# A change to a kernel

A Trainium2 kernel in Tile for eight cores. Each change is traced through the code before it is run; then its result is given, and at the end why.

## The inputs

From the reference program:

~~~python
D_MODEL = 1024
BATCH = 1
SEQ = 256
DEPTH = 2
D_MIX = D_MODEL
GLA_HEADS = 4
GLA_DV = D_MIX // 2 // GLA_HEADS
GLA_DK = GLA_DV // 2
GLA_RANK = 16
GLA_GATE_NORM = 16.0
HG_HEADS = 4
HG_DK = 128
HG_DV = D_MIX // 2 // HG_HEADS
CHUNK = 64
D_FF_DENSE = 2816
N_EXPERTS = 8
TOP_K = 2
D_FF_EXPERT = 3584
PLE_DIM = 256
EPS = 1e-6
HEAD_EPS = 1e-5
F_MIN = 1e-6
GLA_QK = GLA_HEADS * GLA_DK
GLA_V = GLA_HEADS * GLA_DV
HG_K = HG_HEADS * HG_DK
HG_V = HG_HEADS * HG_DV
IN_SPLIT_SIZES = (GLA_QK, GLA_QK, GLA_V, GLA_V, GLA_RANK, GLA_RANK,
                  HG_K, HG_K, HG_K, HG_V, HG_V)
D_IN_PROJ = sum(IN_SPLIT_SIZES)
kernel_name = "hybrid_gla_hgrn2_moe_bidir_encoder"
_drawn_inputs = setup_float32
def setup_float32(seed: int = 0) -> dict:
    key = jax.random.key(0)
    ks = jax.random.split(key, 24)
    f32 = jnp.float32
    def nrm(k, shape, fan_in):
        return jax.random.normal(k, shape, f32) * (fan_in ** -0.5)
    def gain(k, shape):
        return 1.0 + 0.05 * jax.random.normal(k, shape, f32)
    n_dense = (DEPTH + 1) // 2
    n_moe = DEPTH // 2
    return {
        "x": jax.random.normal(ks[0], (BATCH, SEQ, D_MODEL), f32),
        "p": jax.random.normal(ks[1], (DEPTH, BATCH, SEQ, PLE_DIM), f32),
        "w_in": nrm(ks[2], (DEPTH, D_MODEL, D_IN_PROJ), D_MODEL),
        "gla_wg2": nrm(ks[3], (DEPTH, 2, GLA_RANK, GLA_QK), GLA_RANK),
        "gla_bg": 0.1 * jax.random.normal(ks[4], (DEPTH, 2, GLA_QK), f32),
        "hg_lb_logits": jax.random.normal(ks[5], (DEPTH, 2, HG_K), f32),
        "gla_onorm": gain(ks[6], (DEPTH, GLA_DV)),
        "hg_onorm": gain(ks[7], (DEPTH, HG_DV)),
        "w_out": nrm(ks[8], (DEPTH, D_MIX, D_MODEL), D_MIX),
        "norm_mix": gain(ks[9], (DEPTH, D_MODEL)),
        "norm_ffn": gain(ks[10], (DEPTH, D_MODEL)),
        "w_dense_gate": nrm(ks[11], (n_dense, D_MODEL, D_FF_DENSE), D_MODEL),
        "w_dense_up": nrm(ks[12], (n_dense, D_MODEL, D_FF_DENSE), D_MODEL),
        "w_dense_down": nrm(ks[13], (n_dense, D_FF_DENSE, D_MODEL), D_FF_DENSE),
        "w_router": nrm(ks[14], (n_moe, D_MODEL, N_EXPERTS), D_MODEL),
        "w_exp_gate": nrm(ks[15], (n_moe, N_EXPERTS, D_MODEL, D_FF_EXPERT), D_MODEL),
        "w_exp_up": nrm(ks[16], (n_moe, N_EXPERTS, D_MODEL, D_FF_EXPERT), D_MODEL),
        "w_exp_down": nrm(ks[17], (n_moe, N_EXPERTS, D_FF_EXPERT, D_MODEL), D_FF_EXPERT),
        "w_ple_proj": nrm(ks[18], (DEPTH, PLE_DIM, D_MODEL), PLE_DIM),
        "w_ple_gate": nrm(ks[19], (DEPTH, D_MODEL, D_MODEL), D_MODEL),
        "norm_ple": gain(ks[20], (DEPTH, D_MODEL)),
        "norm_final": gain(ks[21], (D_MODEL,)),
    }
def setup_float32(seed=0):
    import zlib
    import numpy as np
    out = dict(_drawn_inputs(seed))
    spreads = {}
    factors = {}
    for name, (base, spread) in spreads.items():
        noise = np.random.default_rng([zlib.crc32(name.encode()), seed]).standard_normal(out[name].shape)
        drawn = base * np.exp(spread * noise) if base else spread * noise
        out[name] = __import__('jax').numpy.asarray(drawn.astype(out[name].dtype))
    for name, factor in factors.items():
        out[name] = (out[name] * factor).astype(out[name].dtype)
    return out
def setup_inputs():
    return {k: jnp.asarray(v).astype(jnp.bfloat16) for k, v in setup_float32(0).items()}
~~~

## The kernel

This version passes the check below. Parts that the changes do not touch are left out, as marked.

~~~python
import numpy as np
import concourse.bass as bass
from concourse import mybir
BF = mybir.dt.bfloat16
F32 = mybir.dt.float32
AF = mybir.ActivationFunctionType
ALU = mybir.AluOpType
EX = ("core_a", "core_b", "hbm")
GROUPS = [list(range(8))]
D = 1024
HALVES = (64, 32, 16, 8, 4)
def input_shard_spec():
    return {
        "w_dense_gate": (None, None, EX),
        "w_dense_up": (None, None, EX),
        "w_dense_down": (None, EX, None),
        "w_exp_gate": (None, EX, None, None),
        "w_exp_up": (None, EX, None, None),
        "w_exp_down": (None, EX, None, None),
    }
def _decay_consts():
    T = 256
    s = np.arange(T)[:, None]
    t = np.arange(T)[None, :]
    def level(h):
        a = (t // (2 * h)) * 2 * h
        up = t >= a + h
        return np.where(up, (s >= a + h) & (s <= t), (s > t) & (s <= a + h - 1)).astype(np.float32)
    def pair(h):
        return ((s // (2 * h) == t // (2 * h)) & (s % (2 * h) < h) & (t % (2 * h) >= h)).astype(np.float32)
    r = (t // 4) * 4 + 1
    diag = ((s > r) & (s <= t)).astype(np.float32) - ((s > t) & (s <= r)).astype(np.float32)
    lv = [level(h) for h in HALVES]
    m = [pair(h) for h in HALVES] + [((s // 4 == t // 4) & (s <= t)).astype(np.float32)]
    cross = level(128)
    out = []
    for d in range(2):
        f = (lambda a: a) if d == 0 else (lambda a: a[::-1, ::-1])
        lo = lambda a: f(a)[:128, :128]
        hi = lambda a: f(a)[128:, 128:]
        cols = [hi(cross), lo(-diag), lo(cross)] + [lo(a) for a in lv] + [lo(diag)]
        cols += [lo(a) for a in m]
        on = np.ones((128, 128), np.float32)
        on[:, 0] = d == 0
        on[:, 1] = d == 1
        cols += [on]
        out.append(np.concatenate(cols, axis=1))
    return np.stack(out)
def kernel(tc, ins, outs):
    import ml_dtypes
    nc = tc.nc
    out = outs[0]
    bf = ml_dtypes.bfloat16
    NPL = 16
    CAP = 88
    dcon = nc.inline_tensor(_decay_consts().astype(bf), name="decay_consts")
    eye = nc.inline_tensor(np.eye(128, dtype=np.float32).astype(bf), name="eye_const")
    tric = nc.inline_tensor(np.triu(np.ones((128, 128), np.float32), 1).astype(bf), name="tri_const")
    selc = nc.inline_tensor(np.repeat(np.eye(8, dtype=np.float32)[:, None, :], 128, axis=1).copy(), name="sel_const")
    pid = nc.sync.partition_id()
    head = pid // 2
    dirn = pid % 2
    with (
        tc.sbuf_pool(name="keep", bufs=1) as keep,
        tc.sbuf_pool(name="wts", bufs=1) as wp,
        tc.sbuf_pool(name="exps", bufs=4) as ep,
        tc.sbuf_pool(name="work", bufs=1) as wk,
        tc.sbuf_pool(name="work2", bufs=1) as wk2,
        tc.psum_pool(name="ps", bufs=1) as pp,
    ):
        nc.scalar.preload_act_table_set("natural_log_exp_and_others")
        jobs = []
        def dma(out, in_):
            jobs.append((out, in_))
        def cost(ap):
            n = 1
            for d in ap.shape:
                n *= d
            return n * 2 / 330e3 * (2 if ap.shape[-1] * 2 < 512 else 1)
        def issue(budget=1e9, after=None):
            while jobs and budget > 0.4:
                o, a = jobs.pop(0)
                budget -= cost(o)
                d = nc.sync.dma_start(out=o, in_=a)
                if after is not None:
                    tc.add_manual_dep(
                        d.ins, after.ins.name, mybir.DependencyInfo(mybir.DependencyClass.Sync, mybir.DependencyReason.DATA), reason="loads beside the exchange"
                    )
                    after = None
        sdma = nc.scalar.dma_start
        def yone():
            return pp.tile([128, 512], F32, name="y", tag="y", bufs=2)
        def one():
            return pp.tile([128, 512], F32, name="b", tag="b", bufs=6)
        recv_a = [keep.tile([128, 8, 2, 32], BF, name=f"recv_a{l}") for l in range(2)]
        recv_b = [keep.tile([128, 8, 32], BF, name=f"recv_b{l}") for l in range(2)]
        recv_v = keep.tile([128, 8, 8, 32], BF, name="recv_v")
        recv_p = [keep.tile([128, 8, 4, 32], BF, name=f"recv_p{h}") for h in range(2)]
        recv_u = keep.tile([128, 8, 8, 32], BF, name="recv_u")
        recv_f = recv_u[:].rearrange("p k r t -> p k (r t)")
        xt = wk2.tile([128, 2, 1024], BF, name="xt", tag="sm0")
        nc.sync.dma_start(out=xt[:, 0, :], in_=ins["x"][0, 0:128, :])
        sdma(out=xt[:, 1, :], in_=ins["x"][0, 128:256, :])
        def load_win(l):
            w = wp.tile([128, 8, 784], BF, name="win", tag="win")
            src = ins["w_in"][l].rearrange("(k p) c -> p k c", p=128)
            segs = [
                (0, 16, 1536 + dirn * 16),
                (144, 128, 2080 + head * 128 + dirn * 512),
                (16, 64, 256 + head * 64),
                (80, 64, head * 64),
                (272, 128, 1568 + head * 128),
                (656, 128, 1024 + head * 128 + dirn * 2592),
                (400, 128, 512 + head * 128),
                (528, 128, 3104 + head * 128),
            ]
            g2 = wp.tile([128, 64], BF, name="wg2", tag="wg2")
            for i, (o, n, c) in enumerate(segs):
                dma(out=w[:, :, o : o + n], in_=src[:, :, bass.ds(c, n)])
                if i == 1:
                    dma(out=g2[0:16, :], in_=ins["gla_wg2"][l, bass.ds(dirn, 1), :, bass.ds(head * 64, 64)].rearrange("o r c -> (o r) c"))
                    dma(out=g2[16:17, :], in_=ins["gla_bg"][l, bass.ds(dirn, 1), bass.ds(head * 64, 64)])
            return w, g2
        def load_square(name, l, tag):
            w = wp.tile([128, 8, 1024], BF, name=tag, tag=tag)
            src = ins[name][l].rearrange("(k p) c -> p k c", p=128)
            for i in range(8):
                dma(out=w[:, i, :], in_=src[:, i, :])
            return w
        def load_ple(l):
            pj = wp.tile([128, 2, 1024], BF, name="wplp", tag="wplp")
            dma(out=pj[:], in_=ins["w_ple_proj"][l].rearrange("(k p) c -> p k c", p=128))
            return load_square("w_ple_gate", l, "wple"), pj
        idn = keep.tile([128, 128], BF, name="idn")
        sdma(out=idn[:], in_=eye[:, :])
        rows = keep.tile([128, 128], BF, name="rows")
        wide = keep.tile([128, 512], BF, name="wide")
        nc.vector.memset(wide[:], 1.0)
        nc.vector.memset(rows[:], 0.0)
        sdma(out=rows[0:16, :], in_=ins["norm_mix"][:, :].rearrange("l (k c) -> (l k) c", c=128))
        win0 = load_win(0)
        dc = keep.tile([128, NPL, 128], BF, name="dc")
        jobs.insert(7, (dc[:], dcon[bass.ds(dirn, 1)].rearrange("o s (a t) -> (o s) a t", t=128)))
        issue()
        rdma = nc.gpsimd.dma_start
        r0 = 16
        for nm in ("norm_ffn", "norm_ple"):
            rdma(out=rows[r0 : r0 + 16, :], in_=ins[nm][:, :].rearrange("l (k c) -> (l k) c", c=128))
            r0 += 16
        rdma(out=rows[48:56, :], in_=ins["norm_final"][:].rearrange("(k c) -> k c", c=128))
        rdma(out=rows[56:58, :], in_=ins["gla_onorm"][:, :])
        rdma(out=rows[58:60, :], in_=ins["hg_onorm"][:, :])
        xown = wk.tile([32, 1024], BF, name="xown", tag="hid")
        dma(out=xown[:], in_=ins["x"][0, bass.ds(pid * 32, 32), :])
        pown = wk.tile([32, 2, 256], BF, name="pown", tag="st")
        dma(out=pown[:], in_=ins["p"][:, 0, bass.ds(pid * 32, 32), :].rearrange("l t c -> t l c"))
        lbrows = keep.tile([1, 2, 128], BF, name="lbrows")
        lbcols = keep.tile([2, 128], BF, name="lbcols")
        lsrc = ins["hg_lb_logits"][:, bass.ds(dirn, 1), bass.ds(head * 128, 128)]
        dma(out=lbcols[:], in_=lsrc.rearrange("l o c -> (l o) c"))
        dma(out=lbrows[:], in_=lsrc.rearrange("l o c -> o l c"))
        sel = keep.tile([128, 8], F32, name="sel")
        dma(out=sel[:], in_=selc[bass.ds(pid, 1)].rearrange("o p e -> (o p) e"))
        wr = keep.tile([128, 8, 8], BF, name="wr")
        dma(out=wr[:], in_=ins["w_router"][0].rearrange("(k p) e -> p k e", p=128))
        tri = keep.tile([128, 128], BF, name="tri")
        dma(out=tri[:], in_=tric[:, :])
        iot = keep.tile([128, 256], F32, name="iot")
        nc.gpsimd.iota(iot[:], [[1, 256]], base=0, channel_multiplier=0, allow_small_or_imprecise_dtypes=True)
        small = jobs[:]
        del jobs[:]
        wout0 = load_square("w_out", 0, "wout")
        for i, job in enumerate(small):
            jobs.insert(2 * i + 1, job)
        wdg = wp.tile([128, 8, 352], BF, name="wdg")
        dma(out=wdg[:], in_=ins["w_dense_gate"][0].rearrange("(k p) f -> p k f", p=128))
        wdu = wp.tile([128, 8, 352], BF, name="wdu")
        dma(out=wdu[:], in_=ins["w_dense_up"][0].rearrange("(k p) f -> p k f", p=128))
        wdd = wp.tile([128, 3, 1024], BF, name="wdd")
        dma(out=wdd[:, 0:2, :], in_=ins["w_dense_down"][0, 0:256, :].rearrange("(k p) c -> p k c", p=128))
        dma(out=wdd[0:96, 2, :], in_=ins["w_dense_down"][0, 256:352, :])
        last = jobs[-2:]
        del jobs[-2:]
        issue()
        jobs.extend(last)
        ones = keep.tile([128, 128], BF, name="ones")
        nc.vector.memset(ones[:], 1.0)
        zer = keep.tile([128, 128], BF, name="zer")
        nc.vector.memset(zer[:], 0.0)
        onesd = keep.tile([128, 128], BF, name="onesd")
        nc.vector.memset(onesd[:], 1.0 / 1024)
        onesv = keep.tile([128, 128], BF, name="onesv")
        nc.vector.memset(onesv[:], 1.0 / 128)
        epsD = keep.tile([128, 1], F32, name="epsD")
        nc.vector.memset(epsD[:], 1e-6)
        epsH = keep.tile([128, 1], F32, name="epsH")
        nc.vector.memset(epsH[:], 1e-5)
        vecs = keep.tile([128, 128], F32, name="vecs")
        mixw = keep.tile([128, 16], F32, name="mixw")
        def warm(n):
            p = one()
            for i in range(n):
                nc.tensor.matmul(p[:], onesd[:], wide[:], start=True, stop=True)
        def opened(p, n, parts=128):
            nc.tensor.matmul(p[0:parts, 0:n], zer[:, 0:parts], wide[:, 0:n], start=True, stop=False)
            return p
        nmix = lambda l, k: mixw[:, 8 * l + k : 8 * l + k + 1]
        nffn = lambda l: vecs[:, 16 + 8 * l : 24 + 8 * l]
        nple = lambda l: vecs[:, 32 + 8 * l : 40 + 8 * l]
        nfin = vecs[:, 48:56]
        def rstd_of(ps, eps, dst, scale=1.0):
            nc.scalar.activation(dst, ps, AF.Ln, bias=eps, scale=scale)
            nc.scalar.activation(dst, dst, AF.Exp, scale=-0.5)
        ss = wk.tile([128, 2], F32, name="ss")
        junk = wk.tile([128, 1024], BF, name="junk", tag="t2a")
        junk2 = wk2.tile([128, 1024], BF, name="junk2", tag="sm1")
        warm(9)
        pt = one()
        nc.tensor.matmul(pt[:, 0:16], rows[0:16, :], idn[0:16, 0:16], start=True, stop=True)
        nc.scalar.activation(junk[:], xt[:, 0, :], AF.Square, accum_out=ss[:, 0:1])
        nc.vector.tensor_tensor_reduce(junk2[:], xt[:, 1, :], xt[:, 1, :], 1.0, 0.0, ALU.mult, ALU.add, ss[:, 1:2])
        rs = wk.tile([128, 2], F32, name="rs")
        rstd_of(ss[:], epsD[:], rs[:], scale=1.0 / 1024)
        nc.vector.tensor_copy(mixw[:], pt[:, 0:16])
        xs = wk2.tile([128, 2, 1024], BF, name="xs", tag="sm1")
        for j in range(2):
            nc.vector.tensor_scalar(xs[:, j, :], xt[:, j, :], rs[:, j : j + 1], None, ALU.mult)
        uT = wk.tile([128, 8, 256], BF, name="uT", tag="t4b")
        for k in range(8):
            pt = one()
            for j in range(2):
                nc.tensor.matmul(pt[:, 128 * j : 128 * j + 128], xs[:, j, 128 * k : 128 * k + 128], idn[:], start=True, stop=True)
            if k % 2 == 0:
                nc.vector.tensor_scalar(uT[:, k, :], pt[:, 0:256], nmix(0, k), None, ALU.mult)
            else:
                nc.scalar.activation(uT[:, k, :], pt[:, 0:256], AF.Copy, scale=nmix(0, k))
        hres = keep.tile([128, 8, 32], F32, name="hres")
        hf = hres[:].rearrange("p k t -> p (k t)")
        pT = keep.tile([128, 2, 2, 32], BF, name="pT")
        lbc = keep.tile([128, 4], F32, name="lbc")
        lbt = keep.tile([128, 4, 128], F32, name="lbt")
        def own_tokens():
            pt = one()
            for k in range(8):
                nc.tensor.matmul(pt[:, 32 * k : 32 * k + 32], xown[:, 128 * k : 128 * k + 128], idn[0:32, 0:32], start=True, stop=True)
            nc.vector.tensor_copy(hf, pt[:, 0:256])
            pt = one()
            for l in range(2):
                for k in range(2):
                    c = 32 * (2 * l + k)
                    nc.tensor.matmul(pt[:, c : c + 32], pown[:, l, 128 * k : 128 * k + 128], idn[0:32, 0:32], start=True, stop=True)
            nc.scalar.copy(pT[:].rearrange("p a b t -> p (a b t)"), pt[:, 0:128])
        def lower_bounds():
            pt = one()
            nc.tensor.matmul(pt[:, 0:2], lbcols[:], idn[0:2, 0:2], start=True, stop=True)
            nc.vector.tensor_copy(lbc[:, 2:4], pt[:, 0:2])
            nc.vector.tensor_tensor(lbc[:, 0:1], lbc[:, 2:3], lbc[:, 3:4], ALU.subtract)
            nc.vector.tensor_scalar(lbc[:, 0:1], lbc[:, 0:1], 40.0, -40.0, ALU.min, ALU.max)
            nc.scalar.activation(lbc[:, 1:2], lbc[:, 0:1], AF.Exp)
            nc.vector.tensor_scalar(lbc[:, 2:3], lbc[:, 1:2], 1.0, None, ALU.add)
            nc.vector.reciprocal(lbc[:, 2:3], lbc[:, 2:3])
            nc.vector.tensor_tensor(lbc[:, 3:4], lbc[:, 1:2], lbc[:, 2:3], ALU.mult)
            pt = one()
            nc.tensor.matmul(pt[:, 0:256], ones[0:1, :], lbrows[:].rearrange("p a b -> p (a b)"), start=True, stop=True)
            nc.vector.tensor_copy(lbt[:, 0:2, :].rearrange("p a b -> p (a b)"), pt[:, 0:256])
            nc.vector.tensor_tensor(lbt[:, 0, :], lbt[:, 0, :], lbt[:, 1, :], ALU.subtract)
            nc.vector.tensor_scalar(lbt[:, 0, :], lbt[:, 0, :], 40.0, -40.0, ALU.min, ALU.max)
            nc.scalar.activation(lbt[:, 1, :], lbt[:, 0, :], AF.Exp)
            nc.vector.tensor_scalar(lbt[:, 2, :], lbt[:, 1, :], 1.0, None, ALU.add)
            nc.vector.reciprocal(lbt[:, 2, :], lbt[:, 2, :])
            nc.vector.tensor_tensor(lbt[:, 3, :], lbt[:, 1, :], lbt[:, 2, :], ALU.mult)
        def local_norm(wvec, dst):
            sq = wk2.tile([128, 8, 32], BF, name="sq")
            nc.vector.tensor_tensor(sq[:], hres[:], hres[:], ALU.mult)
            p = one()
            for k in range(8):
                nc.tensor.matmul(p[:, 0:32], onesd[:], sq[:, k, :], start=k == 0, stop=k == 7)
            rr = wk2.tile([128, 32], F32, name="rr")
            rstd_of(p[:, 0:32], epsD[:], rr[:])
            hw = wk2.tile([128, 8, 32], F32, name="hw")
            nc.gpsimd.tensor_tensor(hw[:], hres[:], wvec.unsqueeze(2).to_broadcast([128, 8, 32]), ALU.mult)
            for h in range(2):
                i = nc.vector.tensor_tensor(dst[:, 4 * h : 4 * h + 4], hw[:, 4 * h : 4 * h + 4], rr[:].unsqueeze(1).to_broadcast([128, 4, 32]), ALU.mult)
            return i
        def mixer(l, u, win, g2, wout):
            mm = nc.tensor.matmul
            as3 = lambda a: a.rearrange("p (s t) -> p s t", t=32)
            send_a = wk2.tile([128, 8, 2, 32], BF, name="send_a")
            send_b = wk2.tile([128, 8, 32], BF, name="send_b")
# ... lines 290 to 296 left out
            glr = wk2.tile([32, 256], BF, name="glr")
            nc.gpsimd.memset(glr[:], 1.0)
            nc.vector.tensor_copy(glr[0:16, :], pa[0:16, 0:256])
            pga = one()
            for j in range(2):
                mm(pga[:, 64 * j : 64 * j + 64], glr[0:17, 128 * j : 128 * j + 128], g2[0:17, :], start=True, stop=True)
            ga = pga[:, 0:128]
            pk = one()
            for c, w0, sw in ((0, 16, 0), (128, 16, 1), (256, 80, 0)):
                for k in range(8):
                    for j in range(2):
                        mm(pk[64 * j : 64 * j + 64, c : c + 128], win[:, k, w0 : w0 + 64], u(k, 1 - j if sw else j), start=k == 0, stop=k == 7, tile_position=(0, 64 * j))
            gm = wk2.tile([128, 3, 128], F32, name="gm")
            nc.scalar.activation(gm[:, 1, :], ga, AF.Abs)
# ... lines 311 to 313 left out
            gg = wk2.tile([128, 2, 64], BF, name="gg")
            nc.vector.tensor_tensor(gg[:].rearrange("p a b -> p (a b)"), gm[:, 0, :], gm[:, 2, :], ALU.subtract)
            zz = [wk.tile([128, 1024], F32, name=n, tag=n) for n in ("z", "e", "sg")]
            z, e, sg = zz
            gh = wk2.tile([128, 2, 128], BF, name="gh")
# ... lines 319 to 323 left out
            if l == 0:
                nc.vector.tensor_scalar(ghf, sg[:, t4], -1.0, float(np.log(1e-6)), ALU.mult, ALU.max)
            else:
                nc.scalar.activation(sg[:, t4], sg[:, t4], AF.Exp, scale=-1.0)
                s3 = sg[:, t4].rearrange("p (a b) -> p a b", a=2)
# ... lines 329 to 331 left out
            gkq = wk2.tile([128, 3, 128], BF, name="gkq")
            nc.vector.tensor_copy(gkq[:].rearrange("p a b -> p (a b)"), pk[:, 0:384])
            def exps(pes, lw, j, pos):
                if j == 0:
                    mm(pes[0], lw, dc[:, 1:5, :], start=True, stop=True, **pos)
                else:
                    mm(pes[0][:, 0:128], lw, dc[:, 1, :], start=True, stop=True, **pos)
                    mm(pes[0][:, 128:256], lw, dc[:, 0, :], start=True, stop=True, **pos)
                    mm(pes[0][:, 256:512], lw, dc[:, 3:5, :], start=True, stop=True, **pos)
                mm(pes[1], lw, dc[:, 5:9, :], start=True, stop=True, **pos)
            pe = [yone(), yone()]
            for j in range(2):
                exps([p[64 * j : 64 * j + 64, :] for p in pe], gg[:, j, :], j, dict(tile_position=(0, 64 * j)))
            px = one()
            for j in range(2):
                mm(px[64 * j : 64 * j + 64, 0:128], gg[:, 1 - j, :], dc[:, 0 if j == 0 else 2, :], start=True, stop=True, tile_position=(0, 64 * j))
            ehg = []
            def hg_exps(j):
                ps = [yone(), yone()] if j else [one(), one()]
                exps([p[:] for p in ps], gh[:, j, :], j, {})
                return ps
            def hg_decays(ps):
                eh = wk2.tile([128, 8, 128], BF, name="ee", bufs=3)
                for i in range(2):
                    nc.scalar.activation(eh[:, 4 * i : 4 * i + 4, :].rearrange("p a b -> p (a b)"), ps[i][:], AF.Exp)
                ehg.append(eh)
# ... lines 358 to 366 left out
            ee = wk2.tile([128, 8, 128], BF, name="ee", bufs=3)
            for i in range(2):
                nc.scalar.activation(ee[:, 4 * i : 4 * i + 4, :].rearrange("p a b -> p (a b)"), pe[i][:], AF.Exp, scale=1.0 / 16)
            if l:
                nc.scalar.activation(ghf, sg[:, t4], AF.Ln)
            else:
                hg_decays(pe0)
            ex = wk2.tile([128, 128], BF, name="ex")
            nc.scalar.activation(ex[:], px[:, 0:128], AF.Exp, scale=1.0 / 16)
            qt = wk2.tile([128, 1, 7, 128], BF, name="qt")
            kt = wk2.tile([128, 1, 7, 128], BF, name="kt")
            kx = wk2.tile([128, 128], BF, name="kx")
            b7 = [128, 7, 128]
            nc.vector.tensor_tensor(qt[:, 0], ee[:, 1:8, :], gkq[:, 2:3, :].to_broadcast(b7), ALU.mult)
            nc.vector.tensor_tensor(kt[:, 0], ee[:, 0:7, :], gkq[:, 0:1, :].to_broadcast(b7), ALU.mult)
            nc.gpsimd.tensor_tensor(kx[:], ex[:], gkq[:, 1, :], ALU.mult)
            hq = wk2.tile([128, 256], BF, name="hq")
            hk = wk2.tile([128, 256], BF, name="hk")
# ... lines 385 to 390 left out
            for t in (t2, t1):
                nc.scalar.activation(sg[:, t], sg[:, t], AF.Exp, scale=-1.0)
            omlb = 1.0 if l == 0 else lbc[:, 3:4]
            nc.vector.scalar_tensor_tensor(hk[:], e[:, 0:256], omlb, sg[:, 0:256], ALU.mult, ALU.mult)
            nc.vector.scalar_tensor_tensor(hq[:], z[:, 256:512], 128.0**-0.5, sg[:, 256:512], ALU.mult, ALU.mult)
# ... lines 396 to 401 left out
            qt2 = wk2.tile([128, 2, 7, 128], BF, name="qt2")
            kt2 = wk2.tile([128, 2, 7, 128], BF, name="kt2")
            def planes(j):
                sl = slice(128 * j, 128 * j + 128)
                nc.vector.tensor_tensor(qt2[:, j], ehg[j][:, 1:8, :], hq[:, sl].unsqueeze(1).to_broadcast(b7), ALU.mult)
                nc.vector.tensor_tensor(kt2[:, j], ehg[j][:, 0:7, :], hk[:, sl].unsqueeze(1).to_broadcast(b7), ALU.mult)
            pl = [(2, 1), (3, 2), (4, 3), (5, 4), (6, 5), (0, 6)]
            def scores(kx_, kk, qq, sm, j):
                p1 = one()
                p2 = one()
                mm(p2[:, 0:128], kx_, qq(0), start=True, stop=True)
                for i in range(2):
                    mm(p2[:, 128 + 128 * i : 256 + 128 * i], kk(pl[4 + i][0]), qq(pl[4 + i][1]), start=True, stop=True)
                for i in range(4):
                    mm(p1[:, 128 * i : 128 * i + 128], kk(pl[i][0]), qq(pl[i][1]), start=True, stop=True)
                raw = wk2.tile([128, 2, 128], BF, name="raw", bufs=2)
                nc.scalar.copy(raw[:].rearrange("p a b -> p (a b)"), p2[:, 128:384])
                nc.gpsimd.tensor_tensor(sm[:, j, 5:7, :], raw[:], dc[:, 13:15, :], ALU.mult)
                nc.scalar.activation(sm[:, j, 4, :], p2[:, 0:128], AF.Copy, scale=fwdcol if j else bwdcol)
                nc.vector.tensor_tensor(sm[:, j, 0:4, :], p1[:].rearrange("p (a b) -> p a b", b=128), dc[:, 9:13, :], ALU.mult)
                return p2
            def attend(kind, p2, sm, j):
                vo = 128 * kind
                o = p2[:, 384:512]
                for i in (0, 1, 2, 3, 4, 5, 6):
                    mm(o, vv[:, 1 - j if i == 4 else j, vo : vo + 128], sm[:, j, i, :], start=i == 0, stop=i == 6)
                if kind:
                    return nc.scalar.copy(send_b[:, 4 * j : 4 * j + 4, :], as3(o))
                return nc.scalar.activation(send_a[:, 4 * j : 4 * j + 4, 0, :], as3(o), AF.Copy, scale=0.125)
            sm = [wk2.tile([128, 2, 7, 128], BF, name=f"sm{i}", tag=f"sm{i}") for i in range(2)]
# ... lines 432 to 435 left out
            planes(1)
            pv = one()
            for j in range(2):
                for k in range(8):
                    mm(pv[:, 256 * j : 256 * j + 256], u(k, j), win[:, k, 400:656], start=k == 0, stop=k == 7)
            vv = wk2.tile([128, 2, 256], BF, name="vv")
            nc.scalar.copy(vv[:].rearrange("p a b -> p (a b)"), pv[:])
            attend(0, pg[0], sm[0], 0)
            sent = attend(0, pg[1], sm[0], 1)
            cc.remote_dma_broadcast_einops(
                recv_a[l][:].rearrange("p r a b -> p r (a b)"), send_a[:].rearrange("p r a b -> p r (a b)"), remote_sem=sem["o%da" % l], rearrange="R p S f -> S p R f"
            )
            issue(2.6 if l else 2.2, sent)
            ph0 = sh0(0)
            ph1 = sh0(1)
            attend(1, ph0, sm[1], 0)
            sent = attend(1, ph1, sm[1], 1)
            cc.remote_dma_broadcast_einops(recv_b[l][:], send_b[:], remote_sem=sem["o%db" % l], rearrange="R p S f -> S p R f")
            after_send(l, sent)
            cc.wait_inc(sem["o%da" % l], 16, acquire=[recv_a[l][:]])
            cc.wait_inc(sem["o%db" % l], 16, acquire=[recv_b[l][:]])
            ra = recv_a[l][:].rearrange("p (h d) k t -> p h d k t", d=2)
            rb = recv_b[l][:].rearrange("p (h d) t -> p h d t", d=2)
            b4 = lambda a: a.rearrange("p (h t) -> p h t", t=32)
            pn = one()
            pm = opened(one(), 256)
            ys = []
            for kind in range(2):
                o = wk2.tile([128, 128], F32, name=f"osum{kind}")
                osq = wk2.tile([128, 128], BF, name=f"osq{kind}")
                rr = wk2.tile([128, 128], F32, name=f"rro{kind}")
                y = wk2.tile([128, 4, 32], BF, name=f"y{kind}")
                o0, o1 = (rb[:, :, 0, :], rb[:, :, 1, :]) if kind else (ra[:, :, 0, 0, :], ra[:, :, 1, 0, :])
                nc.vector.tensor_tensor(b4(o[:]), o0, o1, ALU.add)
                nc.vector.tensor_tensor(osq[:], o[:], o[:], ALU.mult)
                pnk = pn[:, 128 * kind : 128 * kind + 128]
                mm(pnk, onesv[:], osq[:], start=True, stop=True)
                rstd_of(pnk, epsH[:], rr[:])
                nc.vector.tensor_tensor(b4(o[:]), b4(o[:]), ra[:, :, kind, 1, :], ALU.mult)
# ... lines 475 to 480 left out
        def ple_proj(l, pj):
            pr = one()
            for m in range(8):
                for c in range(2):
                    nc.tensor.matmul(pr[:, 32 * m : 32 * m + 32], pj[:, c, 128 * m : 128 * m + 128], pT[:, l, c, :], start=c == 0, stop=c == 1)
            prs = wk2.tile([128, 256], F32, name="prs", tag="gm")
            nc.scalar.activation(prs[:], pr[:, 0:256], AF.Copy, scale=0.5)
            return prs
        def ple(l, w, prs, pg):
            mm = nc.tensor.matmul
            u3 = wk2.tile([128, 8, 32], BF, name="u3")
            sq = wk2.tile([128, 8, 32], BF, name="sq")
            for h in range(2):
                H = slice(4 * h, 4 * h + 4)
# ... lines 495 to 497 left out
            rr = wk2.tile([128, 32], F32, name="rr")
# ... lines 499 to 506 left out
            gz = wk2.tile([128, 256], F32, name="gz")
# ... lines 508 to 514 left out
        def gather(dst, src, name, pat="R p k t -> S p k R t", between=None):
            for h in range(2):
                H = slice(4 * h, 4 * h + 4)
                cc.remote_dma_broadcast_einops(dst[:, H], src[:, H], remote_sem=sem[name + "ab"[h]], repeat=pat)
            if between:
                between()
            for h in range(2):
                cc.wait_inc(sem[name + "ab"[h]], 16, acquire=[dst[:, 4 * h : 4 * h + 4]])
        def glu(dst, pg, n, parts):
            eg = wk2.tile([128, 256], F32, name="eg", bufs=2)
            P = slice(0, parts)
            nc.scalar.activation(eg[P, 0:n], pg[P, 0, :], AF.Silu)
            return nc.vector.tensor_tensor(dst, eg[P, 0:n], pg[P, 1, :], ALU.mult)
        def send_partials(l, part, h):
            cc.remote_dma_broadcast_einops(
                recv_p[h][:].rearrange("p r a b -> p r (a b)"), part[h].rearrange("p r a b -> p r (a b)"), remote_sem=sem["p%d%s" % (l, "ab"[h])], rearrange="R p S f -> S p R f"
            )
        def fold_partials(l):
            n = 5 if l else 8
            for h in range(2):
                cc.wait_inc(sem["p%d%s" % (l, "ab"[h])], 16, acquire=[recv_p[h][:]])
            for h in range(2):
# ... lines 537 to 541 left out
                for r in range(n):
                    nc.tensor.matmul(p[:, 0:128], idn[:], rp(r), start=r == 0, stop=r == n - 1)
                nc.vector.tensor_tensor(hh, hh, p[:, 0:128], ALU.add)
        wrow = [keep.tile([128, 1], F32, name=f"wrow{l}") for l in range(2)]
        fwdcol = keep.tile([128, 1], F32, name="fwdcol")[:]
        bwdcol = keep.tile([128, 1], F32, name="bwdcol")[:]
        idm = keep.tile([128, 32], F32, name="idm")
        def head_gains():
            pt = one()
            nc.tensor.matmul(pt[:, 0:128], rows[:], idn[:], start=True, stop=True)
            nc.vector.tensor_copy(vecs[:], pt[:, 0:128])
            nc.vector.tensor_copy(fwdcol, dc[:, 15, 0:1])
            nc.vector.reduce_sum(idm[:], idn[:].rearrange("p (q t) -> p t q", t=32), axis=mybir.AxisListType.X)
            nc.vector.tensor_copy(bwdcol, dc[:, 15, 1:2])
            for l in range(2):
                nc.vector.tensor_tensor(wrow[l][:], vecs[:, 56 + l : 57 + l], fwdcol, ALU.mult)
                nc.vector.scalar_tensor_tensor(wrow[l][:], vecs[:, 58 + l : 59 + l], bwdcol, wrow[l][:], ALU.mult, ALU.add)
        names = [n + h for n in ("o0", "v0", "p0", "u", "o1", "v1", "p1", "f") for h in "ab"]
        shared = [t[:] for t in recv_a + recv_b + recv_p + [recv_v, recv_u]]
        with tc.manual_schedule(engines={mybir.EngineType.SP, mybir.EngineType.Activation, mybir.EngineType.PE}), tc.collective(replica_groups=GROUPS, shared_outs=shared, sems=16) as cc:
            sem = dict(zip(names, cc.sems))
            flat2 = lambda a: a.rearrange("p a b -> p (a b)")
            wge = ins["w_exp_gate"][0, 0].rearrange("(k p) f -> p k f", p=128)
            wue = ins["w_exp_up"][0, 0].rearrange("(k p) f -> p k f", p=128)
            wde = ins["w_exp_down"][0, 0].rearrange("(f p) c -> p f c", p=128)
            def load_unit(fp, tag=None):
                if tag == "dense":
                    t = [wp.tile([128, 2048], BF, name="u" + x, tag=x)[:] for x in ("wdg", "wdu", "wdd")]
                elif tag:
                    whole = wp.tile([128, 3, 2048], BF, name="unit", tag=tag)
                    t = [whole[:, i, :] for i in range(3)]
                else:
                    t = [ep.tile([128, 2048], BF, name="ue", tag=x)[:] for x in ("ug", "uu", "ud")]
                eg_ = t[0].rearrange("p (k c) -> p k c", c=256)
                eu_ = t[1].rearrange("p (k c) -> p k c", c=256)
                ed_ = t[2].rearrange("p (k c) -> p k c", c=1024)
                for t_, w_ in ((eg_, wge), (eu_, wue)):
                    for h in range(2):
                        dma(out=t_[:, 4 * h : 4 * h + 4, :], in_=w_[:, 4 * h : 4 * h + 4, 256 * fp : 256 * fp + 256])
                for h in range(2):
                    dma(out=ed_[:, h, :], in_=wde[:, 2 * fp + h, :])
                return eg_, eu_, ed_
            def new_part():
                both = wk2.tile([128, 2, 8, 4, 32], BF, name="part", tag="sm1")
                return [both[:, h] for h in range(2)]
            def store_part(part, mp, pd, add=False):
                srcp = pd[:, 0:512].rearrange("p (m s t) -> p s m t", m=2, t=32)
                dstp = part[mp // 2][:, :, 2 * (mp % 2) : 2 * (mp % 2) + 2, :]
                if add:
                    return nc.vector.tensor_tensor(dstp, dstp, srcp, ALU.add)
                return (nc.vector.tensor_copy if mp % 2 else nc.scalar.copy)(dstp, srcp)
            def after_send(l, sent):
                if l == 0:
                    ple0.extend(load_ple(0))
                    issue(6.4, sent)
                    own_tokens()
                else:
                    units.append(load_unit(5, "win"))
                    issue(5.0, sent)
            ple0 = []
            units = []
            mixer(0, lambda k, j=None: uT[:, k, :] if j is None else uT[:, k, 128 * j : 128 * j + 128], *win0, wout0)
            v = wk2.tile([128, 8, 32], BF, name="v")
            vi = local_norm(nffn(0), v[:])
            win1 = load_win(1)
            def beside_v0():
                issue(12.4, vi)
                lower_bounds()
                nc.scalar.preload_act_table_set("silu_and_others")
                pgs.extend(opened(one(), 512, 96 if f == 2 else 128)[:].rearrange("p (a b) -> p a b", a=2) for f in range(3))
                pds.extend(opened(p, 512) for p in (one(), one(), one(), yone()))
            pgs = []
            pds = []
            gather(recv_v[:], v[:], "v0", between=beside_v0)
            hid = wk.tile([128, 3, 256], BF, name="hid", tag="hid")
            for h in range(2):
                for f in range(3):
                    n = 128 if f < 2 else 96
                    for i, w in enumerate((wdg, wdu)):
                        for k in range(4 * h, 4 * h + 4):
                            nc.tensor.matmul(pgs[f][0:n, i, :], w[:, k, 128 * f : 128 * f + n], flat2(recv_v[:, k]), start=False, stop=k == 7 and i == 1)
                    if h:
                        glu(hid[0:n, f, :], pgs[f], 256, n)
            part = new_part()
            for fs in ((0, 1), (2,)):
                for mp in range(4):
                    pd = pds[mp]
                    for i in range(2):
                        m = 2 * mp + i
                        for f in fs:
                            n = 128 if f < 2 else 96
                            nc.tensor.matmul(pd[:, 256 * i : 256 * i + 256], wdd[0:n, f, 128 * m : 128 * m + 128], hid[0:n, f, :], start=False, stop=f == 2 and i == 1)
            for mp in range(4):
                pi = store_part(part, mp, pds[mp])
# ... lines 636 to 640 left out
            def beside_p0():
                issue(8.0, pi)
                prs.append(ple_proj(0, ple0[1]))
                warm(5)
# ... lines 645 to 649 left out
            u1 = wk2.tile([128, 8, 32], BF, name="u1")
            ui = local_norm(vecs[:, 8:16], u1[:])
            units.extend([load_unit(1), load_unit(2), load_unit(3, "dense"), load_unit(4, "wple")])
            def beside_u():
                issue(17.4, ui)
                warm(8)
            gather(recv_u[:], u1[:], "u", between=beside_u)
            mixer(1, lambda k, j=None: flat2(recv_u[:, k]) if j is None else flat2(recv_u[:, k])[:, 128 * j : 128 * j + 128], *win1, wout1)
            v = wk2.tile([128, 8, 32], BF, name="v")
            vi = local_norm(nffn(1), v[:])
# ... lines 660 to 662 left out
            def beside_v1():
                issue(after=vi)
                prts.append(opened(one(), 16))
                warm(8)
# ... lines 667 to 670 left out
            vtok = wk2.tile([128, 2, 1024], BF, name="vtok", tag="sm0")
            tok_copies = []
            for i in range(2):
                for j in range(2):
                    for k in range(4 * i, 4 * i + 4):
                        nc.tensor.matmul(prt[:, 8 * j : 8 * j + 8], vT(k, j), wr[:, k, :], start=False, stop=k == 7 and j == 1)
                for j in range(2):
                    pv = one()
                    for k in range(4):
                        nc.tensor.matmul(pv[:, 128 * k : 128 * k + 128], vT(4 * i + k, j), idn[:], start=True, stop=True)
                    tok_copies.append((vtok[:, j, 512 * i : 512 * i + 512], pv[:]))
            for d_, s_ in tok_copies[0:2]:
                nc.scalar.copy(d_, s_)
            units.append(load_unit(13))
            ple1 = load_ple(1)
            issue(4.77 + 5.4)
            lg = wk.tile([128, 2, 8], F32, name="lg")
            nc.vector.tensor_copy(lg[:].rearrange("p a b -> p (a b)"), prt[:, 0:16])
            mx = wk.tile([128, 2, 8], F32, name="mx")
            sc = wk.tile([128, 5, 2], F32, name="sc")
            ex = wk.tile([128, 2, 2, 8], F32, name="ex")
# ... lines 692 to 705 left out
            mbf = wk.tile([128, 2], BF, name="mbf")
            nc.vector.tensor_copy(mbf[:], mown)
            ppos = one()
            nc.tensor.matmul(ppos[:, 0:1], tri[:], mbf[:, 0:1], start=True, stop=True)
            nc.tensor.matmul(ppos[:, 1:2], tri[:], mbf[:, 1:2], start=True, stop=False)
            nc.tensor.matmul(ppos[:, 1:2], ones[:], mbf[:, 0:1], start=False, stop=True)
            nc.tensor.matmul(ppos[:, 2:3], ones[:], mbf[:, 0:1], start=True, stop=False)
            nc.tensor.matmul(ppos[:, 2:3], ones[:], mbf[:, 1:2], start=False, stop=True)
            pos = wk.tile([128, 4], F32, name="pos")
            nc.vector.tensor_copy(pos[:, 0:3], ppos[:, 0:3])
            cnt = wk.tile([128, 1], mybir.dt.int32, name="cnt")
# ... lines 717 to 724 left out
            def expert_pass(i0, n, get_unit):
                mm = nc.tensor.matmul
                st = wk.tile([128, 2, n], BF, name="st", tag="st")
                sgt = wk.tile([128, 2, n], BF, name="sgt", tag="sgt")
                for j in range(2):
                    nc.vector.tensor_scalar(st[:, j, :], iot[:, i0 : i0 + n], pos[:, j : j + 1], mown[:, j : j + 1], ALU.is_equal, ALU.mult)
                vg = wk.tile([128, 8, n], BF, name="vg", tag="t2a")
# ... lines 732 to 742 left out
                gt = wk.tile([128, 256], BF, name="gt")
                nc.scalar.copy(gt[0:n, :], pg[0:n, 0:256])
                hes = [wk2.tile([128, 2, 128], BF, name=f"he{i}", tag=f"he{i}") for i in range(2)]
# ... lines 746 to 748 left out
                def down(fp, he, ed_):
                    for f in range(2):
                        for q in range(2):
                            mm(yp[q][:], he[:, f, :], ed_[:, f, 512 * q : 512 * q + 512], start=fp == 0 and f == 0, stop=fp == 13 and f == 1)
                late = None
                for fp in range(14):
# ... lines 755 to 761 left out
                    eg = wk2.tile([128, 256], F32, name="eg", bufs=2)
# ... lines 763 to 768 left out
                ys = wk.tile([128, 1024], BF, name="ys", tag="t4b")
# ... lines 770 to 777 left out
            def reload(fp):
                kept = jobs[:]
                del jobs[:]
                u = load_unit(fp)
                issue()
                jobs.extend(kept)
                return u
# ... lines 785 to 798 left out
            hw = wk2.tile([128, 8, 32], BF, name="v")
            nc.gpsimd.tensor_tensor(hw[:], hres[:], nfin.unsqueeze(2).to_broadcast([128, 8, 32]), ALU.mult)
            sq = wk2.tile([128, 8, 32], BF, name="sq")
# ... lines 802 to 805 left out
            rr = wk2.tile([128, 32], F32, name="rr")
            rt = wk.tile([128, 1], F32, name="rt")
# ... lines 808 to 813 left out
            fo = wk2.tile([128, 256], BF, name="fo")
            for h in range(2):
                P = slice(64 * h, 64 * h + 64)
# ... lines 817 to 826 left out
~~~

## The check

Each version is built for the chip and then run in the instruction-level simulator with its race detector on. The run must end, and the outputs must be finite and agree with the reference within bounds. A version can fail by a data race, a semaphore race, a deadlock, NaN or inf, wrong values, a read of memory that it has not written, or a refusal by the build. The simulator fills memory that was never written with NaN and refuses most reads of bytes that still belong to an earlier tile. Tile gives a tile its slot at its first write; tiles of one tag take their slots in the order in which the code first writes them, while other ready work may be reordered; a deadlock over slots is found when the kernel is built.

## Change 1, to the kernel above

~~~diff
--- before.py
+++ after.py
@@ -40,7 +40,7 @@
         hi = lambda a: f(a)[128:, 128:]
         cols = [hi(cross), lo(-diag), lo(cross)] + [lo(a) for a in lv] + [lo(diag)]
         cols += [lo(a) for a in m]
-        on = np.ones((128, 128), np.float32)
+        on = np.ones((128, 2), np.float32)
         on[:, 0] = d == 0
         on[:, 1] = d == 1
         cols += [on]
@@ -54,8 +54,6 @@
     NPL = 16
     CAP = 88
     dcon = nc.inline_tensor(_decay_consts().astype(bf), name="decay_consts")
-    eye = nc.inline_tensor(np.eye(128, dtype=np.float32).astype(bf), name="eye_const")
-    tric = nc.inline_tensor(np.triu(np.ones((128, 128), np.float32), 1).astype(bf), name="tri_const")
     selc = nc.inline_tensor(np.repeat(np.eye(8, dtype=np.float32)[:, None, :], 128, axis=1).copy(), name="sel_const")
     pid = nc.sync.partition_id()
     head = pid // 2
@@ -132,15 +130,19 @@
             dma(out=pj[:], in_=ins["w_ple_proj"][l].rearrange("(k p) c -> p k c", p=128))
             return load_square("w_ple_gate", l, "wple"), pj
         idn = keep.tile([128, 128], BF, name="idn")
-        sdma(out=idn[:], in_=eye[:, :])
+        tri = keep.tile([128, 128], BF, name="tri")
+        for t, step, op in ((idn, 1, ALU.is_equal), (tri, 1, ALU.is_gt)):
+            nc.gpsimd.memset(t[:], 1.0)
+            nc.gpsimd.affine_select(t[:], t[:], [[step, 128]], op, 0.0, base=0, channel_multiplier=-1)
         rows = keep.tile([128, 128], BF, name="rows")
         wide = keep.tile([128, 512], BF, name="wide")
         nc.vector.memset(wide[:], 1.0)
         nc.vector.memset(rows[:], 0.0)
         sdma(out=rows[0:16, :], in_=ins["norm_mix"][:, :].rearrange("l (k c) -> (l k) c", c=128))
+        junk = wk.tile([128, 1024], BF, name="junk", tag="t2a")
         win0 = load_win(0)
         dc = keep.tile([128, NPL, 128], BF, name="dc")
-        jobs.insert(7, (dc[:], dcon[bass.ds(dirn, 1)].rearrange("o s (a t) -> (o s) a t", t=128)))
+        jobs.insert(7, (dc[:].rearrange("p a t -> p (a t)")[:, 0:1922], dcon[bass.ds(dirn, 1)].rearrange("o s c -> (o s) c")))
         issue()
         rdma = nc.gpsimd.dma_start
         r0 = 16
@@ -162,9 +164,8 @@
         sel = keep.tile([128, 8], F32, name="sel")
         dma(out=sel[:], in_=selc[bass.ds(pid, 1)].rearrange("o p e -> (o p) e"))
         wr = keep.tile([128, 8, 8], BF, name="wr")
-        dma(out=wr[:], in_=ins["w_router"][0].rearrange("(k p) e -> p k e", p=128))
-        tri = keep.tile([128, 128], BF, name="tri")
-        dma(out=tri[:], in_=tric[:, :])
+        wrows = wk.tile([16, 512], BF, name="wrows", tag="sgt")
+        dma(out=wrows[:], in_=ins["w_router"][0].rearrange("(r j) e -> r (j e)", j=64))
         iot = keep.tile([128, 256], F32, name="iot")
         nc.gpsimd.iota(iot[:], [[1, 256]], base=0, channel_multiplier=0, allow_small_or_imprecise_dtypes=True)
         small = jobs[:]
@@ -212,7 +213,6 @@
             nc.scalar.activation(dst, ps, AF.Ln, bias=eps, scale=scale)
             nc.scalar.activation(dst, dst, AF.Exp, scale=-0.5)
         ss = wk.tile([128, 2], F32, name="ss")
-        junk = wk.tile([128, 1024], BF, name="junk", tag="t2a")
         junk2 = wk2.tile([128, 1024], BF, name="junk2", tag="sm1")
         warm(9)
         pt = one()
@@ -250,6 +250,19 @@
                     c = 32 * (2 * l + k)
                     nc.tensor.matmul(pt[:, c : c + 32], pown[:, l, 128 * k : 128 * k + 128], idn[0:32, 0:32], start=True, stop=True)
             nc.scalar.copy(pT[:].rearrange("p a b t -> p (a b t)"), pt[:, 0:128])
+        def router_weights():
+            pt = one()
+            for e in range(8):
+                for a in range(2):
+                    nc.tensor.matmul(
+                        pt[64 * a : 64 * a + 64, 8 * e : 8 * e + 8],
+                        wrows[:].rearrange("r (j e) -> r e j", e=8)[:, e, :],
+                        idn[0:16, 0:16].rearrange("r (k a) -> r a k", a=2)[:, a, :],
+                        start=True,
+                        stop=True,
+                        tile_position=(0, 64 * a),
+                    )
+            nc.vector.tensor_copy(wr[:], pt[:, 0:64].rearrange("p (e k) -> p k e", e=8))
         def lower_bounds():
             pt = one()
             nc.tensor.matmul(pt[:, 0:2], lbcols[:], idn[0:2, 0:2], start=True, stop=True)
@@ -445,7 +458,7 @@
             cc.remote_dma_broadcast_einops(
                 recv_a[l][:].rearrange("p r a b -> p r (a b)"), send_a[:].rearrange("p r a b -> p r (a b)"), remote_sem=sem["o%da" % l], rearrange="R p S f -> S p R f"
             )
-            issue(2.6 if l else 2.2, sent)
+            issue(2.0 if l else 2.2, sent)
             ph0 = sh0(0)
             ph1 = sh0(1)
             attend(1, ph0, sm[1], 0)
@@ -597,7 +610,7 @@
                     own_tokens()
                 else:
                     units.append(load_unit(5, "win"))
-                    issue(5.0, sent)
+                    issue(6.4, sent)
             ple0 = []
             units = []
             mixer(0, lambda k, j=None: uT[:, k, :] if j is None else uT[:, k, 128 * j : 128 * j + 128], *win0, wout0)
@@ -607,6 +620,7 @@
             def beside_v0():
                 issue(12.4, vi)
                 lower_bounds()
+                router_weights()
                 nc.scalar.preload_act_table_set("silu_and_others")
                 pgs.extend(opened(one(), 512, 96 if f == 2 else 128)[:].rearrange("p (a b) -> p a b", a=2) for f in range(3))
                 pds.extend(opened(p, 512) for p in (one(), one(), one(), yone()))
~~~

### Trace

1. The hunks, in order.
- `on` becomes (128, 2), so the `decay_consts` rows become shorter.
- The inline tensors `eye_const` and `tri_const` go.
- `idn` and `tri` are filled on GpSimd by `memset` and `affine_select`. `junk` (tag `t2a`) is named earlier. The `dc` load covers columns 0:1922.
- The `wr` DMA is replaced by a DMA into `wrows` [16, 512], pool `wk`, tag `sgt`. The `tri` load goes.
- The old `junk` line goes.
- `router_weights` is added: 16 matmuls into one `b` bank and one VectorE copy into `wr`.
- Layer 1 budgets: 2.6 to 2.0, and 5.0 to 6.4.
- `router_weights()` is called in `beside_v0`.

2. Is 1922 the row length? `cols` holds 3 planes (cross, -diag, cross), 5 levels, 1 diag, then 6 masks: 15 planes, 1920 columns. With `on` that is 1922. `np.stack` gives [2, 128, 1922]; `"o s c -> (o s) c"` on one row gives [128, 1922], equal to the destination slice. The element order is unchanged, so planes 0 to 14 sit where they did.

3. Columns 1922 to 2047 of `dc` are now never written, so a read of them would fail the check. The printed reads are planes 0 to 8 in `exps` and `px`, 9:13 and 13:15 in `scores`, and `dc[:, 15, 0:1]`, `dc[:, 15, 1:2]` in `head_gains`. The last two are columns 1920 and 1921, both loaded, with values d==0 and d==1. No printed line reaches 1922.

4. Do the generated constants match the old ones? The pattern `[[1, 128]]` with `channel_multiplier=-1` and base 0 yields f - p. For `idn`, `is_equal` against zero keeps the 1.0 at f = p and fills 0.0 elsewhere: the identity. For `tri`, `is_gt` keeps f > p, which is `np.triu(..., 1)`: row p, column f, first row ones at 1..127, last row all zero. Both are bf16 in SBUF, which GpSimd may write. The select reads what the memset wrote in the same partitions, and Tile orders the pair and the later PE reads by tile access. The Trainium skill does not describe `affine_select`; the argument order fits out, in, pattern, comparison, fill.

5. Does any reader come before these writes? `idn` is first read by the `pt[:, 0:16]` matmul, after the loop in code. `tri` is read only at `ppos`. The removed names `eye` and `tric` have no other printed use.

6. Moving `junk`: its first write is still the Square activation into `junk[:]`, so the `t2a` slot is taken at the same place in write order. Only the `tile()` call moved.

7. `wrows` contents. Row r, column 8j+e holds w_router[64r + j, e], j in 0..63, r in 0..15: 512 columns. Its job is in `small`, now six entries instead of seven, inserted at odd positions 1..11 among the eight `wout` jobs; the unbounded `issue()` sends all but the last two `wdd` jobs. So the write is issued well before layer 0's exchange.

8. Tag `sgt` is in `wk` with one slot. The other printed user is `sgt` in `expert_pass`, layer 1, after `router_weights` has read `wrows`; that order has no cycle. Hidden mixer lines cannot be judged. The tag is now at least 1024 bytes per partition; at n = 88 the old tile was 352 bytes, so growth is 672 bytes or less, too small to sum without the rest.

9. The matmul by hand. lhsT is `"r (j e) -> r e j"[:, e, :]`, [16, 64]; rhs is `"r (k a) -> r a k"[:, a, :]`, [16, 8], selecting column 2k + a. Output row j, column k is w_router[64(2k+a) + j, e] = w_router[128k + 64a + j, e]. It lands in `pt[64a + j, 8e + k]`.
- First trip e=0, a=0: partitions 0..63, columns 0..7.
- Middle e=4, a=1: partitions 64..127, columns 32..39.
- Last e=7, a=1: columns 56..63.
The copy reads (e k) as k, e, so `wr[p, k, e]` = w_router[128k + p, e], exactly the former `"(k p) e -> p k e"`. Each sum has one nonzero term, and bf16 survives fp32 and back exactly.

10. Could `start=True` repeatedly in one bank harm it? The Trainium skill's PSUM page says it clears has_written bits, not data, over the bank and the written quadrants. No group here spans two matmuls, so nothing is lost. All 128 × 64 read values are written.

11. Legality of `tile_position=(0, 64 * a)`: K = 16 starts at partition 0, and the output starts at 0 or 64, so row 0 and column 64a agree with the TensorE page's rule on start partitions. Both column tiles use the same row tile at row 0, so the PSUM page's case of two writes from different row tiles of one tiling mode into one bank × quadrant does not arise. The moving width is 8, one bank. The copy has one PSUM input and an SBUF output, legal on VectorE.

12. PSUM slots in `beside_v0`: `lower_bounds` takes two transient `b` tiles, `router_weights` one, then three `pgs` and three `pds` fill the six. PE order is manual, so could an opener wait on a copy that waits on PE? The router copy needs only the 16 earlier matmuls; those need `wrows` and `idn`, long produced. The chain ends.

13. Budgets in layer 1. A unit job costs 128·1024·2/330e3 = 0.794. At 2.6 the loop leaves 1.81, 1.01, 0.22: three jobs. At 2.0 it leaves 1.21, 0.41, -0.38: three also, since 0.41 exceeds 0.4. At 5.0 six go; at 6.4 eight. The two extra are later jobs in the same FIFO, at most from `load_unit(5, "win")`. Do they overwrite live `win1`? The last printed `win` read is the `pv` matmul, before `sent`; Tile makes the slot wait on it, and the PE needs nothing from those loads to get there. The remainder goes in `beside_v1`'s unbounded `issue`. Lines 636 to 649, which queue other jobs, are not visible.

14. Weighing: no printed line yields a fault. The riskiest new access is the permuted read of `pt[:, 0:64]` into `wr`, closed by the index identity 64(2k+a)+j = 128k+p and the full cover of columns 0..63. Residual doubt lies in the builder's acceptance of `affine_select` and the K = 16 tile. The forecast is that the version passes.

Verdict before the run: it passes the check (chance of passing: 87 in 100).

### Result

The version passed the check.

## Why change 1 passed

A near version deadlocked:

~~~text
concourse.bass_interp.DeadlockException: Deadlock detected!
Tile glr_1107 (needed by I-1108, InstMemset from kernel.py::303) is waiting for a slot of tag 'glr' (without tag= or offset=, a tile's tag is its name) of pool 'work2' (bufs=1); all of that tag's slots are held by glr_298.
Tile junk_200 (needed by I-214, InstActivation from kernel.py::220) is waiting for a slot of tag 't2a' of pool 'work' (bufs=1); all of that tag's slots are held by wrows_162.
If the tiles on a line above must be live at the same time, raise bufs= for their tag or give some of them another tag.
[cut]
~~~

From that version to this one:

~~~diff
--- before.py
+++ after.py
@@ -140,4 +140,5 @@
         nc.vector.memset(rows[:], 0.0)
         sdma(out=rows[0:16, :], in_=ins["norm_mix"][:, :].rearrange("l (k c) -> (l k) c", c=128))
+        junk = wk.tile([128, 1024], BF, name="junk", tag="t2a")
         win0 = load_win(0)
         dc = keep.tile([128, NPL, 128], BF, name="dc")
@@ -164,6 +165,6 @@
         dma(out=sel[:], in_=selc[bass.ds(pid, 1)].rearrange("o p e -> (o p) e"))
         wr = keep.tile([128, 8, 8], BF, name="wr")
-        wrows = wk.tile([8, 1024], BF, name="wrows", tag="t2a")
-        dma(out=wrows[:], in_=ins["w_router"][0].rearrange("(k p) e -> k (p e)", p=128))
+        wrows = wk.tile([16, 512], BF, name="wrows", tag="sgt")
+        dma(out=wrows[:], in_=ins["w_router"][0].rearrange("(r j) e -> r (j e)", j=64))
         iot = keep.tile([128, 256], F32, name="iot")
         nc.gpsimd.iota(iot[:], [[1, 256]], base=0, channel_multiplier=0, allow_small_or_imprecise_dtypes=True)
@@ -213,5 +214,4 @@
             nc.scalar.activation(dst, dst, AF.Exp, scale=-0.5)
         ss = wk.tile([128, 2], F32, name="ss")
-        junk = wk.tile([128, 1024], BF, name="junk", tag="t2a")
         junk2 = wk2.tile([128, 1024], BF, name="junk2", tag="sm1")
         warm(9)
@@ -254,5 +254,13 @@
             pt = one()
             for e in range(8):
-                nc.tensor.matmul(pt[:, 8 * e : 8 * e + 8], wrows[:].rearrange("k (p e) -> k e p", e=8)[:, e, :], idn[0:8, 0:8], start=True, stop=True)
+                for a in range(2):
+                    nc.tensor.matmul(
+                        pt[64 * a : 64 * a + 64, 8 * e : 8 * e + 8],
+                        wrows[:].rearrange("r (j e) -> r e j", e=8)[:, e, :],
+                        idn[0:16, 0:16].rearrange("r (k a) -> r a k", a=2)[:, a, :],
+                        start=True,
+                        stop=True,
+                        tile_position=(0, 64 * a),
+                    )
             nc.vector.tensor_copy(wr[:], pt[:, 0:64].rearrange("p (e k) -> p k e", e=8))
         def lower_bounds():
~~~

The place most easily broken is the slot that `wrows` holds. Its DMA goes out in the early `issue()`, and its last readers are the matmuls of `router_weights()`, called in `beside_v0` after `mixer(0, ...)`. So it holds its slot through all of layer 0's mixer.

In this version the tag is `sgt`. The only other printed tile of that tag is in `expert_pass`, which is written after `router_weights`, so nothing the mixer needs waits for `wrows`.

In the near version the tag was `t2a`, with `bufs=1`. The message says `junk_200` waits for that slot, held by `wrows_162`. `junk` is first written by the Square activation that also makes column 0 of `ss`. `rs`, `xs`, `uT` and the mixer follow from it, and the PE order is manual, with the router matmuls after the mixer's. The release of `wrows` therefore needs the mixer, which needs `junk`: a cycle. The `glr_1107` line, waiting on `glr_298`, is likely a consequence.

The rule comes from the check's text and the message: a tile takes its slot at its first write, in code order within a tag, and a later tile waits while all of that tag's slots are held. The build found the cycle, so the near version gave no program to run.

The trace in hindsight. Step 8 decided it: `wrows` shares `sgt` only with a tile written after `router_weights`, "that order has no cycle". Step 6 supports it, since `junk` still takes `t2a` at its Square activation.

One detail of step 13 is false: it calls lines 636 to 649 not visible, but lines 641 to 644, with `issue(8.0, pi)`, are printed; only 636 to 640 and 645 to 649 are left out. The verdict does not rest on it. The recounts agree: 15 planes and 1922 columns, six small jobs, three jobs for 2.6 and for 2.0, six for 5.0, eight for 6.4.

Step 8's 672 bytes assumes n = 88 in the left-out calls of `expert_pass`. Step 13 assumes which jobs head the queue, which depends on left-out loads. Step 3 covers printed reads of `dc` only.

The result settles the doubts on `affine_select` and the K = 16 tiles for the build and simulator; a chip run is not run.

To carry over. When an early-loaded tile is put under a shared one-slot tag, find its last reader and check that no later tile of that tag is needed to reach that reader.
